# A change to a kernel

A Trainium2 kernel in raw Bass. Each change is traced through the code before it is run; then its result is given, and at the end why.

## The inputs

From the reference program:

~~~python
D_MODEL = 1024
BATCH = 1
SEQ = 512
DEPTH = 1
CHUNK = 64
N_LEFT_CHUNKS = 8
BAND = (N_LEFT_CHUNKS + 1) * CHUNK
A_HEADS = 8
A_HEAD_DIM = 64
A_WIDTH = A_HEADS * A_HEAD_DIM
REL_CLIP = 256
B_HEADS = 8
B_HEAD_DIM = 64
B_WIDTH = B_HEADS * B_HEAD_DIM
IDX_HEADS = 8
IDX_DIM = 32
TOPK_MAX = 256
Q_BLOCK = 128
ROPE_THETA = 500000.0
ROT_DIM_B = B_HEAD_DIM // 4
ROT_DIM_IDX = IDX_DIM // 4
EPS = 1e-6
NEG = -1e30
SPLIT_SIZES = (
    A_WIDTH, A_WIDTH, A_WIDTH, A_WIDTH,
    B_WIDTH, B_HEAD_DIM, B_HEAD_DIM, B_WIDTH,
    IDX_HEADS * IDX_DIM, IDX_DIM, IDX_HEADS,
    D_MODEL, D_MODEL,
)
IN_WIDTH = sum(SPLIT_SIZES)
DEPTH_2 = 2
N_MIXERS = 2
N_LRU_LAYERS = (DEPTH_2 + 1) // 2
N_FOX_LAYERS = DEPTH_2 // 2
LRU_WIDTH = 1536
LRU_BLOCKS = 12
LRU_BLOCK_W = LRU_WIDTH // LRU_BLOCKS
CONV_WIDTH = 4
LRU_C = 8.0
FOX_HEADS = 16
FOX_HEAD_DIM = 64
FOX_WIDTH = FOX_HEADS * FOX_HEAD_DIM
NEG_INF = -1e30
_drawn_inputs = setup_inputs
def setup_inputs(seed=0):
    out = dict(first_inputs(seed))
    for name, value in second_inputs(seed + 1).items():
        if name != "x":
            out[name + "_2"] = value
    return out
def setup_inputs(seed=0):
    import zlib
    import numpy as np
    out = dict(_drawn_inputs(seed))
    spreads = {}
    factors = {'norm_gain': 4.272,
     'b_merge': 8.0,
     'rel_bias': 6.996,
     'lru_ba_2': 35.425,
     'lru_bx_2': 22.708}
    for name, (base, spread) in spreads.items():
        noise = np.random.default_rng([zlib.crc32(name.encode()), seed]).standard_normal(out[name].shape)
        drawn = base * np.exp(spread * noise) if base else spread * noise
        out[name] = __import__('jax').numpy.asarray(drawn.astype(out[name].dtype))
    for name, factor in factors.items():
        out[name] = (out[name] * factor).astype(out[name].dtype)
    return out
~~~

## The kernel

This version passes the check below. Parts that the changes do not touch are left out, as marked.

~~~python
from contextlib import ExitStack
import numpy as np
S, D, P = 512, 1024, 128
KD = D // P
TB = S // P
HD = 64
CH = 64
TOPK = min(256, S // 4)
LRU_T = 12
LRU_G = 3
A_PAIRS, B_PAIRS, F_PAIRS = 4, 4, 8
PAIR_B0 = A_PAIRS
# ... lines 13 to 15 left out
BIG = 1e30
NOT_ADMITTED, TAKEN = -1e38, -3e38
EXT = 5 * P
RAW, RING = 2, 3
VEC = {}
# ... lines 21 to 24 left out
    VEC[_name] = _at
    _at += _n
NVEC = _at
CON = {"ident": 0, "rot_b": 128, "rot_i": 256, "tri": 384, "half": 512, "upto": 640}
NCON = 640 + S
# ... lines 30 to 42 left out
def make_plan():
# ... lines 44 to 48 left out
    def acc(name, blocks):
        accs.append((name, blocks))
    def whole(name):
        u = unit(name)
        acc(name, [(u, k) for k in range(KD)])
# ... lines 54 to 87 left out
    for g in range(LRU_T // LRU_G):
        w = unit(("wax", g), 2 * LRU_G * P)
        def ri(j):
            acc(("r", LRU_G * g + j), [(w, 2 * j)])
            acc(("i", LRU_G * g + j), [(w, 2 * j + 1)])
        whole(("xb", LRU_G * g))
        whole(("xb", LRU_G * g + 1))
        ri(0)
        whole(("xb", LRU_G * g + 2))
        ri(1)
        whole(("gl", LRU_G * g))
        ri(2)
        whole(("gl", LRU_G * g + 1))
        whole(("gl", LRU_G * g + 2))
    lo = [unit(("lout", j)) for j in range(LRU_T)]
    for t in range(KD):
        acc(("lo", t), [(lo[(LRU_T * t + k) // KD], (LRU_T * t + k) % KD) for k in range(LRU_T)])
# ... lines 105 to 112 stand in the diff
                           for j in range(KD // 2) for i in range(2)])
    whole(("q", PAIR_F0))
    whole(("k", PAIR_F0))
    second = slots_of_heads(PAIR_F0, PAIRS)
# ... lines 117 to 120 left out
    acc(("ssq", 4), [])
# ... lines 122 to 142 left out
def build_program(nc, xT, vecs, rel_ext, b_f, consts, rope, wstream, outT):
# ... lines 144 to 152 left out
    slot, before, ring_order = {}, {}, []
# ... lines 154 to 166 left out
    OFF = [0, P, 3 * P, 6 * P]
    NP = 10 * P
    S_PARTS = [(3,), (0, 2), (1,)]
    S_BANK = [0, 1, 0]
    S_COL = {3: 0, 0: 0, 2: P, 1: 0}
    M_COL = {3: 0, 0: 1, 2: 2, 1: 3}
    T_PARTS = [(0,), (1, 3), (2,)]
    T_BANK = [0, 1, 0]
    T_OFF = {0: 0, 1: 4 * P, 3: 7 * P, 2: 8 * P}
    WK = [0, 0, 2 * P, 5 * P, 9 * P]
    ctx = ExitStack()
    with ctx:
        def sb(name, shape, dt):
            return ctx.enter_context(nc.sbuf_tensor(name, shape, dt))
        def sem(name):
            return ctx.enter_context(nc.semaphore(name))
        XH = sb("xn_hi", [P, KD, S], f32r)
        XL = sb("xn_lo", [P, KD, S], f32r)
# ... lines 185 to 187 left out
        prob = sb("prob", [P, 2, NP], f32)
        PTH = sb("probT_hi", [P, NP], f32r)
        PTL = sb("probT_lo", [P, NP], f32r)
        tmp = sb("tmp", [P, 4, S], f32)
        sq = sb("sq", [P, 2, S], f32)
        rstd = sb("rstd", [P, 2, S], f32)
        sg = sb("gate", [P, 2, S], f32)
        yt = sb("y_f32", [P, 2, S], f32)
        vec = sb("vec", [P, NVEC], f32)
        hvec = sb("half_vec", [P, NVEC], f32)
        g12 = sb("gain12", [P, KD], f32)
        ident = sb("ident", [P, P], f32)
        ones = sb("ones", [P, P], f32)
        rotb = sb("rot_b", [P, P], f32r)
        roti = sb("rot_i", [P, P], f32r)
        idbig = sb("id_big", [P, P], bf16)
        tri = sb("tri", [P, P], bf16)
        upto = sb("upto", [P, S], f32)
# ... lines 206 to 211 left out
        bfb = sb("b_f", [P, 16], f32)
        sp = sb("softplus", [P, 6, 64], f32)
        nsp4 = sb("nsp4", [P, LRU_T], f32)
# ... lines 215 to 219 left out
        QH, QL, KH, KL, VBH, VBL, KBH, KBL, bias, wk, MB, ROPE = zone(0, [
# ... lines 221 to 232 left out
        RES, = zone(75, [("res", [P, KD, S], f32)])
        YLH, YLL = zone(0, [("yl_hi", [P, LRU_T, S], f32r), ("yl_lo", [P, LRU_T, S], f32r)])
        LA, LX, LV, WAXH, WAXL = zone(48, [
            ("decay", [P, LRU_G, S], f32), ("gated_x", [P, LRU_G, S], f32),
            ("mult", [P, LRU_G, S], f32),
            ("wax_hi", [P, 2 * LRU_G * P], f32r), ("wax_lo", [P, 2 * LRU_G * P], f32r)])
# ... lines 239 to 243 left out
        GB = tmp[:, 2:4, :]
        pj = [ctx.enter_context(nc.psum_tensor(f"acc{i}", [P, S], f32)) for i in range(2)]
        sbank = [ctx.enter_context(nc.psum_tensor(f"scores{i}", [P, S], f32)) for i in range(2)]
        tbank = [ctx.enter_context(nc.psum_tensor(f"probT{i}", [P, S], f32)) for i in range(2)]
        obank = [ctx.enter_context(nc.psum_tensor(f"out{i}", [P, S], f32)) for i in range(2)]
        tok = sbank + tbank
# ... lines 250 to 258 stand in the diff
        out_stored = sem("out_stored")
        w_hi = sem("w_hi_ready")
        xn_hi = sem("xn_hi_ready")
# ... lines 262 to 270 left out
        mg_hi = sem("merged_hi_ready")
        xc_hi = sem("conv_hi_ready")
        decay_ready = sem("decay_ready")
# ... lines 274 to 279 stand in the diff
        xn_lo = sem("xn_lo_ready")
        v_lo = sem("v_lo_ready")
        rope_sum = sem("rope_sum_ready")
# ... lines 283 to 292 left out
        mg_sum = sem("merged_sum_ready")
# ... lines 294 to 297 left out
        mult_sq = sem("mult_squared_ready")
        ls_arg = sem("logsig_arg_ready")
        ls_ready = sem("logsig_ready")
# ... lines 301 to 321 left out
        def _(sp):
            for i in range(4):
                sp.dma_start(XT[:, 2 * i:2 * i + 2, :], xT[:, 2 * i:2 * i + 2, :]).then_inc(x_loaded[i], 16)
            for u in range(NU):
                if u >= RAW:
                    sp.wait_ge(w_lo, u - RAW + 1)
                sp.dma_start(wraw[:, u % RAW, 0:widths[u]], wstream[u, :, 0:widths[u]])\
                  .then_inc(w_loaded[u % RAW], 16)
        @block.gpsimd
        def _(pool):
            pool.dma_start(rows_dram, bass.AP(rel_ext.tensor, 0, [[EXT, 8], [0, P], [1, EXT]])).then_inc(ext_written, 16)
            pool.wait_ge(ext_written, 16)
            for h in range(2 * A_PAIRS):
                if h >= 2:
                    pool.wait_ge(mx_ready, 3 * (h - 1))
                pool.dma_start(bias[:, h % 2, :], bass.AP(rows_dram.tensor, P * EXT * h + P - 1, [[EXT - 1, P], [1, S]]))\
# ... lines 338 to 345 stand in the diff
            pool.wait_ge(xn_lo, 3 * KD)
            pool.wait_ge(res_spilled, 16 * KD)
            pool.memset(CQ[:, :, :], 1.0).then_inc(cum_ones, 1)
# ... lines 349 to 365 left out
        def _(pe):
# ... lines 367 to 379 left out
            def close(name, i, last):
                u = blocks_of[name][i][0]
                if PLAN["last_use"][u] == (PLAN["order"][name], i) or i == len(blocks_of[name]) - 1:
                    last.then_inc(gemm_steps, 1)
            def gemm(name, rhs_hi, rhs_lo, first=0, end=None, ready=None):
# ... lines 385 to 388 left out
                for i in range(first, end):
# ... lines 390 to 395 left out
                    last = three(bank_of(name)[:, :], wh, wl, rhs_hi[:, i, :], rhs_lo[:, i, :],
                                 i == 0, i == len(blocks) - 1)
                    close(name, i, last)
            def values(name, width=S):
                blocks = blocks_of[name]
                for i in range(KD):
                    u, half = blocks[i]
                    if half == 0:
                        pe.wait_ge(w_lo, u + 1)
                    if name[0] == "va":
                        pe.wait_ge(xn_lo, i + 1)
                    for t in range(TB):
                        if name == ("vf", 1) and i == 0:
                            pe.wait_ge(v_lo, TB + t + 1)
                        ts = slice(t * P, t * P + P)
                        ws = slice(half * S, half * S + S)
                        o = tok[t][:, :]
                        mm(o, XH[:, i, ts], whi[:, slot[u], ws], start=i == 0, stop=False)
                        mm(o, XH[:, i, ts], wlo[:, slot[u], ws], start=False, stop=False)
                        last = mm(o, XL[:, i, ts], whi[:, slot[u], ws], start=False, stop=i == KD - 1)
                    close(name, i, last)
            def small_values(name, n, xbase=None):
# ... lines 418 to 422 left out
                for t in range(TB):
                    ts = slice(t * P, t * P + P)
                    o = bank_of(name)[:, t * n:t * n + n]
                    for k in range(KD):
# ... lines 427 to 429 left out
                        last = mm(o, XL[:, k, ts], wh, start=False, stop=k == KD - 1)
                last.then_inc(gemm_steps, 1)
            def rotate(name, rot, src):
                open_bank(name)
                pe.wait_ge(*freed(src))
                mm(bank_of(name)[:, :], rot[:, :], KH[:, 0, :], start=True, stop=False)
                mm(bank_of(name)[:, :], rot[:, :], KL[:, 0, :], start=False, stop=True).then_inc(gemm_steps, 1)
            def sum_squares(name, src, count):
                open_bank(name)
                pe.wait_ge(sq_used, count)
                mm(bank_of(name)[:, :], ones[:, :], src, start=True, stop=True).then_inc(gemm_steps, 1)
            def scores(n, part):
                pair, r0 = n // 2, HD * (n % 2)
                rows = slice(r0, r0 + HD)
                if part == 0 and n % 2 == 0:
# ... lines 445 to 451 left out
                    if pair == PAIR_B0:
                        pe.wait_ge(consts_ready, 2)
# ... lines 454 to 459 left out
                for qb in S_PARTS[part]:
# ... lines 461 to 468 left out
                    last = three(o, qh, ql, kh, kl, True, pair < PAIR_B0)
                    if PAIR_B0 <= pair < PAIR_F0:
                        last = mm(o, idbig[:, :], MB[:, OFF[qb]:OFF[qb] + w], start=False, stop=True)
                    elif pair >= PAIR_F0:
# ... lines 473 to 475 left out
                        last = mm(o[:, w - P:w], idbig[:, :], tri[:, :], start=False, stop=True)
                last.then_inc(s_done, 1)
            def transposes(n, part):
# ... lines 479 to 483 left out
                for kb in T_PARTS[part]:
                    for qb in range(kb, TB):
                        last = pe.transpose(tbank[T_BANK[part]][:, col:col + P],
# ... lines 487 to 489 left out
                last.then_inc(t_done, 1)
            def outputs(n):
# ... lines 492 to 494 left out
                for part in range(3):
                    pe.wait_ge(pt_lo, 3 * n + part + 1)
                    for kb in T_PARTS[part]:
# ... lines 498 to 506 left out
                        last = three(obank[n % 2][:, kb * P:S], vh, vl, PTH[:, ps], PTL[:, ps],
                                     kb == 0, kb == 2)
                last.then_inc(o_done, 1)
            def attention(n0, n1, fills, tail):
                for n in range(n0, n1 + 1):
# ... lines 512 to 520 left out
                    for name in names[1 if lead else 0:]:
                        if name[0] == "q_rot":
                            rotate(name, rotb, ("q", name[1]))
                        else:
# ... lines 525 to 534 stand in the diff
            pe.wait_ge(rope_lo, 3)
            pe.wait_ge(v_lo, TB)
            for m in range(24):
                qb, h = m // 8 + 1, m % 8
# ... lines 539 to 561 left out
            def gate_inputs(c):
                pe.wait_ge(xc_lo, c + 1)
                for name in (("r", c), ("i", c)):
# ... lines 565 to 569 left out
                    last = three(bank_of(name)[:, :], wh, wl, PTH[:, cs], PTL[:, cs], True, True)
                    close(name, 0, last)
            for g in range(LRU_T // LRU_G):
                c = LRU_G * g
# ... lines 574 to 579 left out
                gate_inputs(c + 2)
                gemm(("gl", c + 1), XH, XL)
                gemm(("gl", c + 2), XH, XL)
            for t in range(KD):
# ... lines 584 to 596 stand in the diff
            attention(2 * PAIR_F0, 2 * PAIRS, slots_of_heads(PAIR_F0, PAIRS), [])
            for t in range(KD):
                gemm(("fo", t), YFH, YFL, ready=(y_lo, 8 + LRU_T) if t == 0 else None)
            sum_squares(("ssq", 4), sq[:, 0, :], 5 * (KD - 1))
# ... lines 601 to 612 left out
        def vcol(tensor, name, i):
            return tensor[:, VEC[name] + i:VEC[name] + i + 1]
# ... lines 615 to 624 left out
                return rows, YBH[:, pair - PAIR_B0, :], YBL[:, pair - PAIR_B0, :]
            return rows, YFH[:, pair - PAIR_F0, :], YFL[:, pair - PAIR_F0, :]
        class Refill:
            def __init__(self, split):
# ... lines 629 to 645 stand in the diff
                act.wait_ge(w_loaded[u % RAW], 16 * (u // RAW + 1))
                if u in before:
                    act.wait_ge(gemm_steps, unit_free[before[u]])
                dst = WAXH[:, :] if slot[u] is None else whi[:, slot[u], 0:widths[u]]
                A(dst, wraw[:, u % RAW, 0:widths[u]], ACT.Copy).then_inc(w_hi, 1)
            refill = Refill(split)
            def evacuate(name):
                kind, i = name
                refill.need(name)
                act.wait_ge(gemm_steps, acc_done[name])
                if kind not in ("va", "vf"):
                    ps = bank_of(name)
                if kind in ("va", "vf"):
                    vh, _, cols = values_of(name)
                    for t in range(TB):
                        A(vh[:, t, cols], tok[t][:, :], ACT.Copy).then_inc(v_hi, 1)
                elif kind == "vbiw":
                    src = ps[:, 0:72 * TB].rearrange("p (t n) -> p t n", n=72)[:, :, 0:HD]
                    A(VBH[:, :, 0:HD], src, ACT.Copy)
                    A(VBH[:, :, HD:P], src, ACT.Copy).then_inc(acc_act, 1)
                elif name in rope_number:
                    A(KH[:, 0, :], ps[:, :], ACT.Copy).then_inc(acc_act, 1)
                elif kind in ("q", "k"):
                    A((QH if kind == "q" else KH)[:, i % 2, :], ps[:, :], ACT.Copy,
                      scale=HD ** -0.5 if kind == "q" else 1.0).then_inc(acc_act, 1)
                elif kind in ("g", "gl"):
                    if kind == "g" and i >= 2:
                        act.wait_ge(o_taken, 2 * i - 2)
                    if kind == "gl" and i >= 2:
                        act.wait_ge(yl_f32, i - 1)
                    A(sg[:, i % 2, :], ps[:, :], ACT.Tanh, scale=0.5).then_inc(acc_act, 1)
                elif kind == "za":
                    A(GA[:, i, :], ps[:, :], ACT.Tanh, scale=0.5, bias=vcol(hvec, "bma", i))\
                        .then_inc(freed(name)[0], 1)
                elif kind == "zb":
                    if i == 0:
                        act.wait_ge(rope_lo, 8)
                    if i >= 2:
                        act.wait_ge(mg_sum, i - 1)
                    A(GB[:, i % 2, :], ps[:, :], ACT.Tanh, scale=0.5, bias=vcol(hvec, "bmb", i))\
                        .then_inc(freed(name)[0], 1)
                elif kind == "xb":
                    if i >= 2:
                        act.wait_ge(xc_ready, i - 1)
                    A(prob[:, i % 2, 3:3 + S], ps[:, :], ACT.Copy).then_inc(freed(name)[0], 1)
                elif kind in ("r", "i"):
                    if kind == "r" and i >= 1:
                        act.wait_ge(mult_sq, i)
                    A(tmp[:, 0 if kind == "r" else 1, :], ps[:, :], ACT.Tanh, scale=0.5,
                      bias=vcol(hvec, "ba" if kind == "r" else "bx", i)).then_inc(freed(name)[0], 1)
                refill.after(name)
# ... lines 697 to 701 left out
            def exps(n, part):
                act.wait_ge(mx_ready, 3 * n + part + 1)
                for qb in S_PARTS[part]:
# ... lines 705 to 707 left out
                    src = p if n < 2 * A_PAIRS else sbank[S_BANK[part]][:, S_COL[qb]:S_COL[qb] + w]
                    last = A(p, src, ACT.Exp, bias=nmx[:, n % 2, c:c + 1],
                             accum_out=rs[:, n % 2, c:c + 1])
                last.then_inc(exp_done, 1)
            def transposed(n, part):
# ... lines 713 to 715 left out
                A(PTH[:, c:c + w], tbank[T_BANK[part]][:, 0:w], ACT.Copy).then_inc(pt_hi, 1)
            def y_parts(n):
                if n % 2 == 1:
                    act.wait_ge(o_taken, n + 1)
                    A(gated(n)[1], yt[:, (n // 2) % 2, :], ACT.Copy).then_inc(y_hi, 1)
# ... lines 721 to 740 left out
            def square(src, t, scale=1.0, into=None):
                if t == 0:
                    A(sq[:, into or 0, :], src, ACT.Square, scale=scale).then_inc(sq_ready, 1)
                else:
                    k = squares[0]
                    A(yt[:, k % 2, :], src, ACT.Square, scale=scale).then_inc(sq_ready, 1)
                    squares[0] += 1
            def normalised(r):
                for t in range(KD):
                    act.wait_ge(xn_f32, KD * r + t + 1)
                    A(XH[:, t, :], tmp[:, 2 + t % 2, :], ACT.Copy).then_inc(xn_hi, 1)
            for t in range(KD):
                if t % 2 == 0:
                    act.wait_ge(x_loaded[t // 2], 16)
# ... lines 755 to 761 stand in the diff
            evacuate(("va", 0))
            evacuate(("vbiw", 0))
            for name in (("ik", 0), ("iq", 0), ("iq", 1), ("kb", 0)):
                evacuate(name)
                rotated(name)
            for m in range(24):
                act.wait_ge(index_done, m + 1)
                if m >= 2:
# ... lines 770 to 779 stand in the diff
                A(MGH[:, t, :], yt[:, t % 2, :], ACT.Copy, scale=0.5).then_inc(mg_hi, 1)
            for t in range(KD):
                if t >= 2:
                    evacuate(("zb", t))
                refill.need(("pb", t))
                merged(t)
                refill.after(("pb", t))
            def residual_squares(kind, used, finals=False):
                for t in range(KD):
                    refill.need((kind, t))
                    act.wait_ge(*freed((kind, t)))
                    src = (RES if kind != "fo" else RES2)[:, t, :]
                    if finals:
                        if t > 1:
                            act.wait_ge(sq_used, used + 2 * (t - 1))
                        if t == 0:
                            A(sq[:, 0, :], src, ACT.Square).then_inc(sq_ready, 1)
                            A(sq[:, 1, :], src, ACT.Square, scale=vcol(vec, "final1", t)).then_inc(sq_ready, 1)
                        else:
                            A(yt[:, 0, :], src, ACT.Square).then_inc(sq_ready, 1)
                            A(yt[:, 1, :], src, ACT.Square, scale=vcol(vec, "final1", t)).then_inc(sq_ready, 1)
                    else:
                        if t >= 3:
                            act.wait_ge(sq_used, used + t - 2)
                        square(src, t)
                    refill.after((kind, t))
            residual_squares("wout", KD - 1, finals=True)
# ... lines 807 to 814 stand in the diff
            def decays(c):
                j = c % LRU_G
                evacuate(("r", c))
                evacuate(("i", c))
                if c >= LRU_G:
                    act.wait_ge(yl_f32, c - LRU_G + 1)
                act.wait_ge(la_ready, c + 1)
                A(LA[:, j, :], tmp[:, 2, :], ACT.Exp)
                A(tmp[:, 3, :], tmp[:, 2, :], ACT.Exp, scale=2.0)
                A(sq[:, 0, :], tmp[:, 2, :], ACT.Tanh, scale=-1.0).then_inc(decay_ready, 1)
            def yl_parts(c):
                act.wait_ge(yl_f32, c + 1)
                A(YLH[:, c, :], yt[:, c % 2, :], ACT.Copy).then_inc(y_hi, 1)
            for g in range(LRU_T // LRU_G):
                c = LRU_G * g
# ... lines 830 to 839 left out
                act.wait_ge(mult_sq, c + LRU_G)
                A(LV[:, :, :], LV[:, :, :], ACT.Sqrt, scale=0.25).then_inc(mult_ready, 1)
# ... lines 842 to 848 left out
            A(rstd[:, 0, :], tmp[:, 0, :], ACT.Sqrt).then_inc(root_ready, 1)
            normalised(2)
            refill.need(("f", 0))
            act.wait_ge(ls_arg, 2)
            A(sp[:, 1, :], sp[:, 1, :], ACT.Exp).then_inc(ls_exp, 1)
# ... lines 854 to 861 left out
            A(rstd[:, 0, :], tmp[:, 0, :], ACT.Sqrt).then_inc(root_ready, 1)
        @block.vector
        def _(dve):
            T = dve.tensor_tensor
            TS = dve.tensor_scalar
            STT = dve.scalar_tensor_tensor
            own = [0]
            def step(ins):
                own[0] += 1
                ins.then_inc(dve_own, 1)
            def settle():
                dve.wait_ge(dve_own, own[0])
            def split(u):
                dve.wait_ge(w_hi, u + 1)
                raw = wraw[:, u % RAW, 0:widths[u]]
# ... lines 877 to 883 stand in the diff
                return STT(dst, src, scale, hi, ALU.mult, ALU.subtract)
            def evacuate(name):
                kind, i = name
                refill.need(name)
                if name in act_read:
                    dve.wait_ge(acc_act, act_read[name])
                elif kind not in ("va", "vf"):
                    dve.wait_ge(gemm_steps, acc_done[name])
                if kind in ("va", "vf"):
                    vh, vl, cols = values_of(name)
                    first = 0 if kind == "va" else TB * (1 + i)
                    for t in range(TB):
                        dve.wait_ge(v_hi, first + t + 1)
                        low(vl[:, t, cols], tok[t][:, :], vh[:, t, cols]).then_inc(v_lo, 1)
                    refill.after(name)
                    return
                ps, free = bank_of(name), freed(name)[0]
                if kind == "vbiw":
                    both = ps[:, 0:72 * TB].rearrange("p (t n) -> p t n", n=72)
                    low(VBL[:, :, 0:HD], both[:, :, 0:HD], VBH[:, :, 0:HD])
                    low(VBL[:, :, HD:P], both[:, :, 0:HD], VBH[:, :, HD:P])
                    TS(iw[:, :, :], both[:, :, HD:72], 8 ** -0.5 * 32 ** -0.5, None, ALU.mult).then_inc(free, 1)
                elif name in rope_number:
                    cos = ROPE[:, 2 if kind in ("ik", "iq") else 0, :]
                    low(KL[:, 0, :], ps[:, :], KH[:, 0, :])
                    T(tmp[:, 0, :], ps[:, :], cos, ALU.mult).then_inc(free, 1)
                elif kind in ("q", "k"):
                    hi, lo = (QH, QL) if kind == "q" else (KH, KL)
                    low(lo[:, i % 2, :], ps[:, :], hi[:, i % 2, :],
                        HD ** -0.5 if kind == "q" else 1.0).then_inc(free, 1)
                elif kind in ("g", "gl"):
                    STT(sg[:, i % 2, :], sg[:, i % 2, :], 1.0, ps[:, :], ALU.add, ALU.mult).then_inc(free, 1)
                refill.after(name)
            def rotated(name):
# ... lines 918 to 920 left out
                T(tmp[:, 1, :], bank_of(rot)[:, :], sin, ALU.mult).then_inc(freed(rot)[0], 1)
# ... lines 922 to 924 left out
                T(tmp[:, 2, :], tmp[:, 0, :], tmp[:, 1, :], ALU.add).then_inc(rope_sum, 1)
# ... lines 926 to 928 left out
                low(lo, tmp[:, 2, :], hi, HD ** -0.5 if name[0] == "q" else 1.0).then_inc(rope_lo, 1)
                refill.after(rot)
            def row_max(n, part):
# ... lines 932 to 934 left out
                for qb in S_PARTS[part]:
                    w, c = P * (qb + 1), M_COL[qb]
                    src = sbank[S_BANK[part]][:, S_COL[qb]:S_COL[qb] + w]
# ... lines 938 to 949 left out
            def probabilities(n):
# ... lines 951 to 953 left out
                for qb in range(TB):
                    p = prob[:, n % 2, OFF[qb]:OFF[qb] + P * (qb + 1)]
                    c = M_COL[qb]
                    last = TS(p, p, rcp[:, n % 2, c:c + 1], None, ALU.mult)
                last.then_inc(prob_ready, 1)
# ... lines 959 to 964 left out
            def take_output(n):
# ... lines 966 to 969 left out
                STT(yt[rows, pair % 2, :], obank[n % 2][rows, :], 0.5, sg[rows, pair % 2, :],
                    ALU.mult, ALU.mult).then_inc(o_taken, 1)
# ... lines 972 to 1002 left out
            def one_square(t, used, buf, total=0):
                dve.wait_ge(sq_used, used)
                T(sq[:, total, :], sq[:, total, :], yt[:, buf, :], ALU.add).then_inc(sq_used, 1)
            def normalise(r, src, gain, root):
# ... lines 1007 to 1011 left out
                def part(t):
                    dve.wait_ge(xn_hi, KD * r + t + 1)
                    low(XL[:, t, :], tmp[:, 2 + t % 2, :], XH[:, t, :]).then_inc(xn_lo, 1)
# ... lines 1015 to 1019 left out
            def log_sigmoid(src, n, dst, count):
                u, s, s2, p = (sp[:, j, 0:n] for j in (1, 2, 3, 4))
                STT(u, src, -1.0, src, ALU.mult, ALU.min).then_inc(ls_arg, 1)
                dve.wait_ge(ls_exp, count)
                step(TS(s, u, 2.0, None, ALU.add))
                settle()
                step(dve.reciprocal(s, s))
                settle()
                step(T(s, s, u, ALU.mult))
                settle()
                step(T(s2, s, s, ALU.mult))
                settle()
                step(TS(p, s2, 1.0 / 17, None, ALU.mult))
                settle()
                for k in range(7, 0, -1):
                    step(STT(p, p, 1.0 / (2 * k + 1), s2, ALU.add, ALU.mult))
                    settle()
                step(STT(p, p, 1.0, s, ALU.add, ALU.mult))
                settle()
# ... lines 1039 to 1070 stand in the diff
                evacuate(name)
                rotated(name)
            for m in range(24):
                j, h = m // 8 + 1, m % 8
                w = P * (j + 1)
                dve.wait_ge(index_relu, m + 1)
                src, dst = prob[:, m % 2, 0:w], wk[:, WK[j]:WK[j] + w]
                if h == 0:
                    TS(dst, src, iw[:, j, 0:1], None, ALU.mult).then_inc(index_sum, 1)
                else:
                    dve.wait_ge(index_sum, m)
                    STT(dst, src, iw[:, j, h:h + 1], dst, ALU.mult, ALU.add).then_inc(index_sum, 1)
# ... lines 1083 to 1095 left out
            for t in range(KD):
                top_round()
                refill.need(("za", t))
                refill.after(("za", t))
            rounds -= KD
            evacuate(("q", 0))
            evacuate(("k", 0))
            left = [rounds]
            def select(n):
                for _ in range(2 if n < 2 else 1):
                    if left[0] > 0:
                        top_round()
                        left[0] -= 1
                        if left[0] == 0:
# ... lines 1110 to 1115 stand in the diff
                    refill.need(("zb", t))
                    refill.after(("zb", t))
                refill.need(("pb", t))
                for name, gate, m in ((("pa", t), GA[:, t, :], 0), (("pb", t), GB[:, t % 2, :], 1)):
# ... lines 1120 to 1124 left out
                    STT(tmp[:, m, :], gate, 1.0, bank_of(name)[:, :], ALU.add, ALU.mult)\
# ... lines 1126 to 1128 left out
                T(yt[:, t % 2, :], tmp[:, 0, :], tmp[:, 1, :], ALU.add).then_inc(mg_sum, 1)
                dve.wait_ge(mg_sum, t + 1)
                dve.wait_ge(mg_hi, t + 1)
                low(MGL[:, t, :], yt[:, t % 2, :], MGH[:, t, :], 0.5).then_inc(mg_lo, 1)
                refill.after(("pb", t))
            def residual(kind, res, ready, used, buf, double=False):
# ... lines 1135 to 1140 left out
                    else:
                        dve.wait_ge(sq_ready, ready + t + 1)
                        if t > 0:
                            one_square(t, used + t - 1, (buf + t - 1) % 2)
# ... lines 1145 to 1157 stand in the diff
            two = ("ssq", 2)
            dve.wait_ge(gemm_steps, acc_done[two])
            STT(tmp[:, 1, :], bank_of(two)[:, :], 1.0 / D, tmp[:, 0, :], ALU.mult, ALU.mult)\
                .then_inc(freed(two)[0], 1)
            dve.wait_ge(*freed(two))
            step(TS(tmp[:, 1, :], tmp[:, 1, :], EPS, None, ALU.add))
            settle()
            dve.reciprocal(tmp[:, 1, :], tmp[:, 1, :]).then_inc(var_ready, 1)
            dve.wait_ge(root_ready, 2)
# ... lines 1167 to 1178 stand in the diff
                dve.wait_ge(*freed(("xb", c)))
                if c >= 2:
                    dve.wait_ge(mult_sq, c - 1)
                tap = lambda i: vcol(vec, "conv_w", 4 * c + i)
                step(TS(xc, xb[:, 3:3 + S], tap(3), vcol(vec, "conv_b", c), ALU.mult, ALU.add))
                for i in (2, 1):
                    settle()
                    step(STT(xc, xb[:, i:i + S], tap(i), xc, ALU.mult, ALU.add))
                settle()
                STT(xc, xb[:, 0:S], tap(0), xc, ALU.mult, ALU.add).then_inc(xc_ready, 1)
                refill.after(("xb", c))
# ... lines 1190 to 1193 left out
            def decays(c):
                j = c % LRU_G
                refill.need(("i", c))
                settle()
                dve.wait_ge(*freed(("r", c)))
# ... lines 1199 to 1207 stand in the diff
                step(T(LX[:, j, :], LX[:, j, :], LV[:, j, :], ALU.mult))
                settle()
                step(dve.tensor_tensor_scan(LV[:, j, :], LA[:, j, :], LX[:, j, :], 0.0, ALU.mult, ALU.add))
                settle()
                dve.wait_ge(*freed(("gl", c)))
                STT(yt[:, c % 2, :], sg[:, c % 2, :], 0.5, LV[:, j, :], ALU.mult, ALU.mult).then_inc(yl_f32, 1)
# ... lines 1214 to 1216 left out
                dve.wait_ge(y_hi, tiles_y[0])
                low(YLL[:, c, :], yt[:, c % 2, :], YLH[:, c, :]).then_inc(y_lo, 1)
            for g in range(LRU_T // LRU_G):
                c = LRU_G * g
# ... lines 1221 to 1230 stand in the diff
                scan(c + 1)
                evacuate(("gl", c + 2))
                yl_parts(c + 1)
                scan(c + 2)
                yl_parts(c + 2)
            residual("lo", RES, 3 * KD, 3 * (KD - 1), KD - 1)
            inverse_variance(("ssq", 3), tmp[:, 0, :]).then_inc(var_ready, 1)
            dve.wait_ge(root_ready, 3)
            normalise(2, RES, lambda t: vcol(vec, "gain3", t), rstd[:, 0, :])
            refill.need(("f", 0))
            dve.wait_ge(gemm_steps, acc_done[("f", 0)])
            for t in range(TB):
                last = T(sp[:, 0, t * 16:t * 16 + 16], bank_of(("f", 0))[:, t * 16:t * 16 + 16], bfb[:, :], ALU.add)
            last.then_inc(freed(("f", 0))[0], 1)
# ... lines 1245 to 1250 stand in the diff
            dve.wait_ge(*freed(("cum", 0)))
            for j in range(3):
                step(dve.tensor_copy(cparts(0, j), rest))
                settle()
                if j < 2:
                    step(T(rest, rest, cparts(0, j), ALU.subtract))
# ... lines 1257 to 1264 stand in the diff
            attention(2 * PAIR_F0, 2 * PAIRS, slots_of_heads(PAIR_F0, PAIRS), [], lambda n: None)
            dve.wait_ge(res_back, 16)
            residual("fo", RES2, 4 * KD, 4 * (KD - 1), 2 * (KD - 1))
            inverse_variance(("ssq", 4), tmp[:, 0, :]).then_inc(var_ready, 1)
            dve.wait_ge(root_ready, 4)
            for t in range(KD):
                STT(RES2[:, t, :], RES2[:, t, :], vcol(vec, "final2", t), rstd[:, 0, :], ALU.mult, ALU.mult)\
                    .then_inc(out_ready, 1)
def constants():
    con = np.zeros((P, NCON), np.float32)
    con[:, 0:P] = np.eye(P)
    tables = np.zeros((P, 4, S), np.float32)
    for i, (head, rot) in enumerate(((HD, HD // 4), (32, 32 // 4))):
        half = rot // 2
# ... lines 1279 to 1299 left out
    for u, (kind, i) in enumerate(PLAN["units"]):
# ... lines 1301 to 1315 left out
        elif kind in ("q", "k", "g") and i < PAIR_B0:
            part = columns(w_in, {"q": 0, "k": 512, "g": 1536}[kind] + i * P, P)
        elif kind in ("q", "g") and i < PAIR_F0:
            part = columns(w_in, {"q": 2048, "g": 2688}[kind] + (i - PAIR_B0) * P, P)
        elif kind in ("q", "k", "g"):
# ... lines 1321 to 1336 left out
        elif kind in ("vf0", "vf1"):
# ... lines 1338 to 1342 left out
def kernel(**inputs):
# ... lines 1344 to 1348 left out
    vecs = np.concatenate([
# ... lines 1350 to 1355 left out
    con, tables = constants()
# ... lines 1357 to 1376 left out
~~~

## The check

Each version is built for the chip and then run in the instruction-level simulator with its race detector on. The run must end, and the outputs must be finite and agree with the reference within bounds. A version can fail by a data race, a semaphore race, a deadlock, NaN or inf, wrong values, a read of memory that it has not written, or a refusal by the build. The simulator fills memory that was never written with NaN and refuses most reads of bytes that still belong to an earlier tile.

## Change 1, to the kernel above

~~~diff
--- before.py
+++ after.py
@@ -105,8 +105,9 @@
     acc(("ssq", 3), [])
     u = unit(("f", 0), KD * 16)
     acc(("f", 0), [(u, k) for k in range(KD)])
-    acc(("cum", 0), [])
     for half in range(2):
+        if half == 1:
+            acc(("cum", 0), [])
         for j in range(KD // 2):
             unit(("vf%d" % half, j))
         acc(("vf", half), [(units.index(("vf%d" % half, j)), i)
@@ -250,9 +251,10 @@
         x_loaded = [sem(f"x_loaded{i}") for i in range(4)]
         w_loaded = [sem(f"w_loaded{i}") for i in range(RAW)]
         const_loaded = sem("const_loaded")
+        vec_loaded = sem("vec_loaded")
         ext_written = sem("ext_written")
         bias_loaded = [sem(f"bias_loaded{i}") for i in range(2)]
-        res_loaded = sem("res_loaded")
+        res_loaded = [sem(f"res_loaded{t}") for t in range(KD)]
         res_spilled = sem("res_spilled")
         res_back = sem("res_back_loaded")
         cum_moved = sem("cum_moved")
@@ -274,6 +276,7 @@
         mult_ready = sem("mult_ready")
         ls_exp = sem("logsig_exp_ready")
         act_own = sem("act_own")
+        ones_ready = sem("ones_ready")
         consts_ready = sem("consts_ready")
         w_lo = sem("w_lo_ready")
         xn_f32 = sem("xn_f32_ready")
@@ -338,8 +341,9 @@
                     .then_inc(bias_loaded[h % 2], 16)
                 pool.wait_ge(bias_loaded[h % 2], 16 * (h // 2 + 1))
                 pool.memset(bias[0:CH, h % 2, S - CH:S], -BIG).then_inc(bias_ready, 1)
-            pool.wait_ge(mg_sum, KD)
-            pool.dma_start(RES[:, :, :], xT).then_inc(res_loaded, 16)
+            for t in range(KD):
+                pool.wait_ge(mg_sum, t + 1)
+                pool.dma_start(RES[:, t, :], xT[:, t, :]).then_inc(res_loaded[t], 16)
             for t in range(KD):
                 pool.wait_ge(*freed(("lo", t)))
                 pool.dma_start(res_dram[:, t, :], RES[:, t, :]).then_inc(res_spilled, 16)
@@ -525,10 +529,11 @@
                             gemm(name, XH, XL)
                     if n > n0:
                         outputs(n - 1)
-            pe.wait_ge(consts_ready, 1)
+            pe.wait_ge(ones_ready, 1)
             sum_squares(("ssq", 0), sq[:, 0, :], KD - 1)
             values(("va", 0))
             small_values(("vbiw", 0), 72)
+            pe.wait_ge(consts_ready, 1)
             for name in (("ik", 0), ("iq", 0), ("iq", 1), ("kb", 0)):
                 gemm(name, XH, XL)
                 rotate((name[0] + "_rot", name[1]), rotb if name[0] == "kb" else roti, name)
@@ -584,13 +589,13 @@
                 gemm(("lo", t), YLH, YLL, ready=(y_lo, 8) if t == 0 else None)
             sum_squares(("ssq", 3), sq[:, 0, :], 4 * (KD - 1))
             small_values(("f", 0), 16, 2 * KD)
+            values(("vf", 0))
             open_bank(("cum", 0))
             pe.wait_ge(ls_ready, 2)
             for kb in range(TB):
                 last = mm(bank_of(("cum", 0))[0:16, kb * P:S], sp[:, 5, kb * 16:kb * 16 + 16],
                           upto[:, 0:S - kb * P], start=kb == 0, stop=kb == TB - 1)
             last.then_inc(gemm_steps, 1)
-            values(("vf", 0))
             values(("vf", 1))
             gemm(("q", PAIR_F0), XH, XL)
             gemm(("k", PAIR_F0), XH, XL)
@@ -629,17 +634,19 @@
                 self.next, self.split = 0, split
             def need(self, name):
                 for u, _ in blocks_of[name]:
-                    while self.next <= u:
-                        self.split(self.next)
-                        self.next += 1
+                    self.upto(u)
+            def upto(self, u):
+                while self.next <= u:
+                    self.split(self.next)
+                    self.next += 1
             def after(self, name):
                 while self.next < NU and unit_free.get(before.get(self.next), 0) <= acc_done[name]:
                     self.split(self.next)
                     self.next += 1
         @block.scalar
         def _(act):
-            for dst, src in ((vec[:, :], vecs), (tmp[:, 0:3, :].rearrange("p a b -> p (a b)")[:, 0:NCON], consts),
-                             (ROPE[:, :, :], rope), (bfb[:, :], b_f.to_broadcast([P, 16]))):
+            act.dma_start(vec[:, :], vecs).then_inc(vec_loaded, 16)
+            for dst, src in ((wk[:, 0:NCON], consts), (ROPE[:, :, :], rope), (bfb[:, :], b_f.to_broadcast([P, 16]))):
                 act.dma_start(dst, src).then_inc(const_loaded, 16)
             A = act.activation
             def split(u):
@@ -755,7 +762,7 @@
                 if t >= 3:
                     act.wait_ge(sq_used, t - 2)
                 square(XT[:, t, :], t)
-            refill.after(("ssq", 0))
+            refill.upto(RAW - 1)
             act.wait_ge(var_ready, 1)
             A(rstd[:, 0, :], tmp[:, 3, :], ACT.Sqrt).then_inc(root_ready, 1)
             normalised(0)
@@ -770,10 +777,13 @@
                     act.wait_ge(index_sum, m - 1)
                 w = P * (m // 8 + 2)
                 A(prob[:, m % 2, 0:w], tok[m % 4][:, 0:w], ACT.Relu).then_inc(index_relu, 1)
+            act.wait_ge(consts_ready, 1)
             for t in range(KD):
                 evacuate(("za", t))
             evacuate(("q", 0))
             evacuate(("k", 0))
+            act.wait_ge(ls_arg, 1)
+            A(sp[:, 1, 0:LRU_T], sp[:, 1, 0:LRU_T], ACT.Exp).then_inc(ls_exp, 1)
             attention(0, 2 * PAIR_F0, slots_of_heads(0, PAIR_F0), [("zb", 0), ("zb", 1)])
             def merged(t):
                 act.wait_ge(mg_sum, t + 1)
@@ -807,8 +817,6 @@
             act.wait_ge(var_ready, 2)
             A(rstd[:, :, :], tmp[:, 0:2, :], ACT.Sqrt).then_inc(root_ready, 1)
             normalised(1)
-            act.wait_ge(ls_arg, 1)
-            A(sp[:, 1, 0:LRU_T], sp[:, 1, 0:LRU_T], ACT.Exp).then_inc(ls_exp, 1)
             def conv_parts(c):
                 act.wait_ge(xc_ready, c + 1)
                 A(PTH[:, (c % 2) * S:(c % 2) * S + S], prob[:, c % 2, 640:640 + S], ACT.Copy).then_inc(xc_hi, 1)
@@ -877,7 +885,13 @@
                 hi, lo = ((WAXH[:, :], WAXL[:, :]) if slot[u] is None else
                           (whi[:, slot[u], 0:widths[u]], wlo[:, slot[u], 0:widths[u]]))
                 T(lo, raw, hi, ALU.subtract).then_inc(w_lo, 1)
-            refill = Refill(split)
+            class Late(Refill):
+                last = None
+                def after(self, name):
+                    if self.last is not None:
+                        super().after(self.last)
+                    self.last = name
+            refill = Late(split)
             def low(dst, src, hi, scale=1.0):
                 if scale == 1.0:
                     return T(dst, src, hi, ALU.subtract)
@@ -1039,32 +1053,34 @@
                 step(TS(s, src, 0.0, None, ALU.min))
                 settle()
                 STT(dst, p, -2.0, s, ALU.mult, ALU.add).then_inc(ls_ready, 1)
-            dve.memset(ones[:, :], 1.0)
-            dve.wait_ge(const_loaded, 64)
-            cst = tmp[:, 0:3, :].rearrange("p a b -> p (a b)")
-            step(dve.tensor_copy(ident[:, :], cst[:, CON["ident"]:CON["ident"] + P]))
-            dve.tensor_copy(rotb[:, :], cst[:, CON["rot_b"]:CON["rot_b"] + P])
-            dve.tensor_copy(roti[:, :], cst[:, CON["rot_i"]:CON["rot_i"] + P])
-            dve.tensor_copy(tri[:, :], cst[:, CON["tri"]:CON["tri"] + P])
-            dve.tensor_copy(MB[:, 0:P], cst[:, CON["half"]:CON["half"] + P])
-            dve.tensor_copy(upto[:, :], cst[:, CON["upto"]:CON["upto"] + S])
-            settle()
-            TS(idbig[:, :], ident[:, :], BIG, None, ALU.mult)
-            step(T(g12[:, :], vec[:, VEC["final1"]:VEC["final1"] + KD],
-                   vec[:, VEC["gain2"]:VEC["gain2"] + KD], ALU.mult))
-            TS(hvec[:, :], vec[:, :], 0.5, None, ALU.mult).then_inc(consts_ready, 1)
+            dve.memset(ones[:, :], 1.0).then_inc(ones_ready, 1)
             for t in range(1, KD):
                 dve.wait_ge(sq_ready, t + 1)
                 one_square(t, t - 1, (t - 1) % 2)
-            refill.after(("ssq", 0))
             def inverse_variance(name, dst):
                 dve.wait_ge(gemm_steps, acc_done[name])
                 TS(dst, bank_of(name)[:, :], 1.0 / D, EPS, ALU.mult, ALU.add).then_inc(freed(name)[0], 1)
                 dve.wait_ge(*freed(name))
                 return dve.reciprocal(dst, dst)
             inverse_variance(("ssq", 0), tmp[:, 3, :]).then_inc(var_ready, 1)
+            refill.upto(RAW - 1)
+            dve.wait_ge(vec_loaded, 16)
             dve.wait_ge(root_ready, 1)
             normalise(0, XT, lambda t: vcol(vec, "gain1", t), rstd[:, 0, :])
+            dve.wait_ge(const_loaded, 48)
+            con = lambda name, n=P: wk[:, CON[name]:CON[name] + n]
+            step(dve.tensor_copy(ident[:, :], con("ident")))
+            dve.tensor_copy(rotb[:, :], con("rot_b"))
+            dve.tensor_copy(roti[:, :], con("rot_i"))
+            dve.tensor_copy(tri[:, :], con("tri"))
+            dve.tensor_copy(MB[:, 0:P], con("half"))
+            dve.tensor_copy(upto[:, :], con("upto", S))
+            settle()
+            TS(idbig[:, :], ident[:, :], BIG, None, ALU.mult)
+            step(T(g12[:, :], vec[:, VEC["final1"]:VEC["final1"] + KD],
+                   vec[:, VEC["gain2"]:VEC["gain2"] + KD], ALU.mult))
+            TS(hvec[:, :], vec[:, :], 0.5, None, ALU.mult).then_inc(consts_ready, 1)
+            dve.wait_ge(consts_ready, 1)
             evacuate(("va", 0))
             evacuate(("vbiw", 0))
             for name in (("ik", 0), ("iq", 0), ("iq", 1), ("kb", 0)):
@@ -1110,6 +1126,9 @@
                             settle()
                             TS(MB[:, P:NP], wk[:, :], TAKEN, -1.0, ALU.is_equal, ALU.add)\
                                 .then_inc(consts_ready, 1)
+            log_sigmoid(vec[:, VEC["ap"]:VEC["ap"] + LRU_T], LRU_T, sp[:, 5, 0:LRU_T], 1)
+            dve.wait_ge(ls_ready, 1)
+            step(TS(nsp4[:, :], sp[:, 5, 0:LRU_T], 4.0, None, ALU.mult))
             attention(0, 2 * PAIR_F0, slots_of_heads(0, PAIR_F0), [("zb", 0), ("zb", 1)], select)
             for t in range(KD):
                 if t >= 2:
@@ -1145,13 +1164,14 @@
                 for t in range(KD):
                     name = (kind, t)
                     refill.need(name)
+                    if kind == "wout":
+                        dve.wait_ge(res_loaded[t], 16)
                     dve.wait_ge(gemm_steps, acc_done[name])
                     T(res[:, t, :], bank_of(name)[:, :], res[:, t, :], ALU.add).then_inc(freed(name)[0], 1)
                     if t > 0:
                         squares(t - 1)
                     refill.after(name)
                 squares(KD - 1)
-            dve.wait_ge(res_loaded, 16)
             residual("wout", RES, KD, KD - 1, 0, double=True)
             step(inverse_variance(("ssq", 1), tmp[:, 0, :]))
             settle()
@@ -1167,12 +1187,8 @@
             step(T(rstd[:, 1, :], rstd[:, 0, :], rstd[:, 1, :], ALU.mult))
             settle()
             normalise(1, RES, lambda t: g12[:, t:t + 1], rstd[:, 1, :])
-            for t in range(KD):
-                STT(RES[:, t, :], RES[:, t, :], vcol(vec, "final1", t), rstd[:, 0, :], ALU.mult, ALU.mult)
-            dve.memset(prob[:, :, 0:3], 0.0)
-            log_sigmoid(vec[:, VEC["ap"]:VEC["ap"] + LRU_T], LRU_T, sp[:, 5, 0:LRU_T], 1)
-            dve.wait_ge(ls_ready, 1)
-            step(TS(nsp4[:, :], sp[:, 5, 0:LRU_T], 4.0, None, ALU.mult))
+            step(dve.memset(prob[:, :, 0:3], 0.0))
+            settle()
             def convolve(c):
                 xb, xc = prob[:, c % 2, :], prob[:, c % 2, 640:640 + S]
                 refill.need(("xb", c))
@@ -1199,9 +1215,12 @@
                 TS(tmp[:, 2, :], tmp[:, 0, :], 1.0, nsp4[:, c:c + 1], ALU.add, ALU.mult).then_inc(la_ready, 1)
                 dve.wait_ge(*freed(("i", c)))
                 STT(LX[:, j, :], tmp[:, 1, :], 1.0, prob[:, c % 2, 640:640 + S], ALU.add, ALU.mult)
+                refill.after(("i", c))
+            def squared_mult(c):
                 dve.wait_ge(decay_ready, c + 1)
-                STT(LV[:, j, :], tmp[:, 3, :], 1.0, sq[:, 0, :], ALU.add, ALU.mult).then_inc(mult_sq, 1)
-                refill.after(("i", c))
+                STT(LV[:, c % LRU_G, :], tmp[:, 3, :], 1.0, sq[:, 0, :], ALU.add, ALU.mult).then_inc(mult_sq, 1)
+            def residual_x1(t):
+                STT(RES[:, t, :], RES[:, t, :], vcol(vec, "final1", t), rstd[:, 0, :], ALU.mult, ALU.mult)
             def scan(c):
                 j = c % LRU_G
                 dve.wait_ge(mult_ready, c // LRU_G + 1)
@@ -1221,10 +1240,15 @@
                 convolve(c)
                 convolve(c + 1)
                 decays(c)
+                squared_mult(c)
                 convolve(c + 2)
                 decays(c + 1)
+                residual_x1(2 * g)
+                squared_mult(c + 1)
                 evacuate(("gl", c))
                 decays(c + 2)
+                residual_x1(2 * g + 1)
+                squared_mult(c + 2)
                 scan(c)
                 evacuate(("gl", c + 1))
                 yl_parts(c)
@@ -1245,6 +1269,8 @@
             dve.wait_ge(*freed(("f", 0)))
             log_sigmoid(sp[:, 0, :], 64, sp[:, 5, :], 2)
             refill.after(("f", 0))
+            dve.wait_ge(res_spilled, 16 * KD)
+            evacuate(("vf", 0))
             dve.wait_ge(gemm_steps, acc_done[("cum", 0)])
             rest = tmp[0:16, 0, :]
             dve.tensor_copy(rest, bank_of(("cum", 0))[0:16, :]).then_inc(freed(("cum", 0))[0], 1)
@@ -1257,8 +1283,6 @@
                 last = TS(cparts(1, j), cparts(0, j), -1.0, None, ALU.mult)
                 settle()
             last.then_inc(cum_split, 1)
-            dve.wait_ge(res_spilled, 16 * KD)
-            evacuate(("vf", 0))
             evacuate(("vf", 1))
             evacuate(("q", PAIR_F0))
             evacuate(("k", PAIR_F0))
~~~

### Trace

1. The hunks in order:
 - Plan: `("cum", 0)` moves between `vf 0` and `vf 1`.
 - Semaphores: `vec_loaded` and `ones_ready` are new; `res_loaded` becomes eight.
 - Pool: eight RES loads, each after `mg_sum >= t+1`.
 - PE: `ones_ready` gates `ssq 0`; `consts_ready` is awaited after `vbiw`; the cum matmuls follow `vf 0`.
 - `Refill.upto` is new. The constants load into `wk[:, 0:NCON]`, not `tmp`.
 - ACT: `refill.upto(RAW - 1)`, a `consts_ready` wait before `za`, and the first logsig Exp before attention.
 - DVE: `Late` refill, constants after `normalise(0)`, the first `log_sigmoid` before attention, per-tile RES waits, `squared_mult` and `residual_x1` split out, `vf 0` before the cum evacuation.

2. Do the constants fit in `wk`? NCON = 640 + 512 = 1152. `TS(MB[:, P:NP], wk[:, :], ...)` makes wk 9P = 1152 columns wide, and `WK[3] + 4P` is also 5P + 4P = 9P. The fit is exact.

3. Who else touches wk early? The zone list is left out in part, but its names run `bias, wk, MB, ROPE`. The passing code fills bias, MB and ROPE near the start, so the neighbouring bytes are not in use by XT. The index scores write wk only after `dve.wait_ge(consts_ready, 1)`, which the last constants instruction raises, after all the copies on DVE. No overwrite of a pending copy remains.

4. Load counts: `const_loaded` now receives three increments of 16, and DVE waits for 48, the full sum, so the shared semaphore cannot pass with data missing. It agrees with the Trainium skill (DMA: Bandwidth & Descriptors), where only the full 16 of a DMA means that all its data landed. `vec` has its own semaphore at 16, awaited before `gain1` is read. ROPE and bfb are read after 48.

5. Consumers of constants: PE `rotate` follows `pe.wait_ge(consts_ready, 1)`. The square sum needs only `ones`, whose memset raises `ones_ready`. ACT first reads `hvec` in `za`, after its new wait. `idbig` reads `ident` after `step` and `settle`. Count 2 of `consts_ready` still comes from the MB mask. These close.

6. Startup: ACT splits units 0 and 1 before waiting for `var_ready`; DVE splits them after raising it and before `root_ready`. DVE needs `w_hi` 2, which ACT raises first. Unit 2 is loaded after `w_lo >= 1`. PE's `values(("va", 0))` needs unit 2 later; DVE reaches `need` in `evacuate(("va", 0))` after `normalise(0)` and the constants, and neither depends on PE's `va`. No cycle.

7. Does `Late` starve ACT? `split(u)` on ACT needs the load of u, which needs DVE's split of u-2. After `va` ACT may try units 4, 5, 6 (ring 3). Units 4 and 5 need DVE splits 2 and 3, done by `need`. Unit 6 needs DVE split 4, which DVE's `need(("vbiw", 0))` gives before any new wait on ACT, provided that unit 4 is vbiw's; the plan lines there are left out.

8. One-unit names: at `za t`, ACT's `after` frees one unit, DVE lags by one name, and RAW = 2 allows a lag of one unit. The loop calls `need` each trip, so it advances at t = 0, a middle t and t = 7.

9. The recurrent group, where wax follows the third gl: call wax of group g+1 unit w, then xb units w+1, w+2. `i(c+2)` frees wax g, so ACT can split w and w+1; w+1 needs DVE split w-1, the third gl, freed by `xb(c+2)`. DVE processes that name at `after(("i", c+1))`, before `decays(c+2)`. Next, ACT's `gl(c+1)` wants w+2, needing DVE split w, handled by DVE in its own `evacuate(("gl", c+1))`. DVE first passes `scan(c)`, which needs `mult_ready`. ACT's Sqrt comes at a printed place after `mult_sq >= c + LRU_G`; ACT's gl evacuation around it is left out, so only unseen lines could make a cycle.

10. The split decay: ACT `r` for i waits `mult_sq >= i`. At g = 0, `squared_mult(0)` gives 1 before `convolve(2)` (which needs 1) and `decays(1)` (r1 needs 1). `squared_mult(1)` gives 2 before `decays(2)`. `squared_mult(2)` gives 3, opening the Sqrt, then `scan(0)`. At g = 3 the counts are 10, 11, 12. LX is written before `mult_sq`, so the chain through ACT's `mult_ready` still covers `scan`. tmp and sq are not refilled before `mult_sq`, as ACT's next r waits for it.

11. `residual_x1` covers t = 2g and 2g+1, g = 0..3: all of 0..7 once. It reads `rstd[:, 0, :]`, which is rewritten only after `var_ready` 3, past the loop. RES is next read in `residual("lo", ...)`, after group 3's `mult_sq`/`mult_ready` round trip, which follows `residual_x1(7)` on DVE. The memset of `prob[:, :, 0:3]` has its own `settle`, replacing the waits that went with the moved log-sigmoid.

12. First log-sigmoid: DVE raises `ls_arg` 1 after evacuating `k 0`; ACT waits for it after its own `k 0`. ACT has already served DVE's `acc_act` waits, so the Exp and `ls_exp` 1 follow. The second use keeps count 2. `nsp4` is stepped and settled in `decays`.

13. RES tiles: can a load overwrite live data? RES lies at zone 75. The old wait was `mg_sum >= KD`; the new one frees tile t after merge t. If the aliased buffer is GA, of the same shape with tile t last read for merge t, the load is ordered. If it were the rhs of pa and pb, read whole by PE each t, it would race. The zone lines are left out, so nothing printed shows the latter. On the reader side, each T waits on its own `res_loaded[t] >= 16`, one semaphore per DMA.

14. The cum move: plan and PE both order `vf 0`, cum, `vf 1`, so `acc_done` agrees with `gemm_steps`. `vf 0` uses tok banks and does not wait on `ls_ready`. DVE raises `ls_ready` 2, waits `res_spilled`, evacuates `vf 0`, then waits for cum. PE's `vf 1` waits `v_lo` from TB+1 on, which that evacuation gives. If ACT runs ahead on `vf 1` units it waits on DVE, while the printed cum split needs only DVE and PE. `rest` in tmp row 0 is free, since `root_ready` 3 was awaited. No cycle shows.

15. Weighing: the printed counts and orders agree everywhere. The riskiest new access is the early per-tile RES load, ordered by `pool.wait_ge(mg_sum, t + 1)` for its tile and by `dve.wait_ge(res_loaded[t], 16)` for its reader; the aliasing is unseen. Next is the lag of `Late`, covered by `need` before each evacuation. The forecast is a pass.

Verdict before the run: it passes the check (chance of passing: 80 in 100).

### Result

The version passed the check.

## Why change 1 passed

A near version deadlocked:

~~~text
DeadlockException: Deadlock detected!
simulate(): machine quiescent with 28 timeline(s) still parked — deadlock:
  core 0 I-349: parked on SemWait { wait: SyncWait { sync_type: semaphore, id: 149, ant_name: Some("row_max_ready"), wait_mode: sem_ge_imm, wait_value: Some(3), wait_reg: None }, receive_overhead_ns: 8 }
  core 0 I-460: parked on SemWait { wait: SyncWait { sync_type: semaphore, id: 142, ant_name: Some("w_lo_ready"), wait_mode: sem_ge_imm, wait_value: Some(1), wait_reg: None }, receive_overhead_ns: 12 }
[cut]
~~~

From that version to this one:

~~~diff
--- before.py
+++ after.py
@@ -635,7 +635,9 @@
             def need(self, name):
                 for u, _ in blocks_of[name]:
-                    while self.next <= u:
-                        self.split(self.next)
-                        self.next += 1
+                    self.upto(u)
+            def upto(self, u):
+                while self.next <= u:
+                    self.split(self.next)
+                    self.next += 1
             def after(self, name):
                 while self.next < NU and unit_free.get(before.get(self.next), 0) <= acc_done[name]:
@@ -761,5 +763,5 @@
                     act.wait_ge(sq_used, t - 2)
                 square(XT[:, t, :], t)
-            refill.after(("ssq", 0))
+            refill.upto(RAW - 1)
             act.wait_ge(var_ready, 1)
             A(rstd[:, 0, :], tmp[:, 3, :], ACT.Sqrt).then_inc(root_ready, 1)
@@ -1056,5 +1058,4 @@
                 dve.wait_ge(sq_ready, t + 1)
                 one_square(t, t - 1, (t - 1) % 2)
-            refill.after(("ssq", 0))
             def inverse_variance(name, dst):
                 dve.wait_ge(gemm_steps, acc_done[name])
@@ -1063,4 +1064,5 @@
                 return dve.reciprocal(dst, dst)
             inverse_variance(("ssq", 0), tmp[:, 3, :]).then_inc(var_ready, 1)
+            refill.upto(RAW - 1)
             dve.wait_ge(vec_loaded, 16)
             dve.wait_ge(root_ready, 1)
~~~

The weak place is the start of the weight ring. ACT raises `root_ready` only after its first splits, and DVE waits for `root_ready` 1 before `normalise(0)`. `refill.upto(RAW - 1)` limits ACT to units 0 and 1, whose loads wait on nothing because `if u >= RAW` is false. DVE splits the same two after raising `var_ready` and before waiting for `root_ready`, so unit 2 can load once `w_lo` reaches 1.

The near version called `refill.after(("ssq", 0))` on both engines. On DVE that is `Late`, whose first call finds `last` None and only records the name, so nothing is split. On ACT the plain `after` runs on from unit 0 while the next unit has no predecessor, which with RING = 3 reaches unit 2. The ring lines are left out, but the parked wait for `w_lo` 1 shows that DVE never split unit 0, and units 0 and 1 load without a wait, so unit 2 is where ACT can stop. ACT's unit 2 needs a second load into raw slot 0, which SP holds at `sp.wait_ge(w_lo, 1)`. DVE would raise `w_lo` only past `root_ready`, which ACT has not reached.

The message's `w_lo_ready` wait for 1 fits PE's first `va` wait, held up by that cycle. Its `row_max_ready` wait for 3 fits Pool's bias wait at h = 2, `pool.wait_ge(mx_ready, 3 * (h - 1))`, a bystander. The rule comes from the code's own semaphore waits.

On a chip. No chip run of this version is shown, and a pass in the simulator leaves that open.

The trace in hindsight. The forecast was right. Step 6 decided it: units 0 and 1 are split on both engines before `root_ready` is needed, and unit 2's load waits for `w_lo >= 1`. It did not contrast this with `after` under `Late`, which the near run shows to be fatal. Steps 7 and 9 rested partly on left-out plan and ACT lines, and step 13 on the left-out zone lines; the pass settles those doubts for the simulator only.

To carry over. When one engine's refill is made to lag by a call, check at start-up that its first call still splits the units whose raw slots the other engine needs before it raises the semaphore the lagging engine awaits.
